# A change to a kernel

A Trainium2 kernel in Tile for eight cores. Each change is traced through the code before it is run; then its result is given, and at the end why.

## The inputs

From the reference program:

~~~python
D_MODEL = 1024
BATCH = 1
SEQ = 2048
DEPTH = 1
N_META = 16
GRID_W = 64
HEAD_DIM = 128
N_Q_HEADS = 4
N_KV_HEADS = 2
Q_GROUP = N_Q_HEADS // N_KV_HEADS
ATTN_W = N_Q_HEADS * HEAD_DIM
KV_W = N_KV_HEADS * HEAD_DIM
N_FOURIER_GROUPS = 4
FOURIER_GROUP_W = 128
FOURIER_W = N_FOURIER_GROUPS * FOURIER_GROUP_W
MIX_W = ATTN_W + FOURIER_W
IN_PROJ_W = ATTN_W + 2 * KV_W + FOURIER_W
D_FF = 4 * D_MODEL
Q_BLOCK = 128
ROPE_THETA = 10000.0
ROPE_AXIS_DIM = HEAD_DIM // 2
RMS_EPS = 1e-6
kernel_name = 'hymba_axial_gqa_fnet_encoder_block'
_drawn_inputs = setup_float32
def setup_float32(seed: int = 0) -> dict:
    key = jax.random.key(0)
    ks = jax.random.split(key, 16)
    f32 = jnp.float32
    def gain(k, shape):
        return 1.0 + 0.02 * jax.random.normal(k, shape, f32)
    x = jax.random.normal(ks[0], (BATCH, SEQ, D_MODEL), f32)
    meta_tokens = jax.random.normal(ks[1], (N_META, D_MODEL), f32)
    g_mix = gain(ks[2], (DEPTH, D_MODEL))
    w_in = jax.random.normal(ks[3], (DEPTH, D_MODEL, IN_PROJ_W), f32) * D_MODEL ** -0.5
    g_q = gain(ks[4], (DEPTH, HEAD_DIM))
    g_k = gain(ks[5], (DEPTH, HEAD_DIM))
    w_fourier = jax.random.normal(ks[6], (DEPTH, N_FOURIER_GROUPS, FOURIER_GROUP_W, FOURIER_GROUP_W), f32) * FOURIER_GROUP_W ** -0.5
    g_attn_out = gain(ks[7], (DEPTH, ATTN_W))
    g_fourier_out = gain(ks[8], (DEPTH, FOURIER_W))
    w_out = jax.random.normal(ks[9], (DEPTH, MIX_W, D_MODEL), f32) * MIX_W ** -0.5
    g_mlp = gain(ks[10], (DEPTH, D_MODEL))
    w_up = jax.random.normal(ks[11], (DEPTH, D_MODEL, D_FF), f32) * D_MODEL ** -0.5
    w_down = jax.random.normal(ks[12], (DEPTH, D_FF, D_MODEL), f32) * D_FF ** -0.5
    g_final = gain(ks[13], (D_MODEL,))
    return {'x': x, 'meta_tokens': meta_tokens, 'g_mix': g_mix, 'w_in': w_in, 'g_q': g_q, 'g_k': g_k,
            'w_fourier': w_fourier, 'g_attn_out': g_attn_out, 'g_fourier_out': g_fourier_out, 'w_out': w_out,
            'g_mlp': g_mlp, 'w_up': w_up, 'w_down': w_down, 'g_final': g_final}
def setup_float32(seed=0):
    import zlib
    import numpy as np
    out = dict(_drawn_inputs(seed))
    spreads = {}
    factors = {'g_q': 5.227,
     'g_k': 4.577,
     'g_attn_out': 5.432,
     'g_fourier_out': 5.578,
     'g_mlp': 3.862,
     'g_final': 2.742}
    for name, (base, spread) in spreads.items():
        noise = np.random.default_rng([zlib.crc32(name.encode()), seed]).standard_normal(out[name].shape)
        drawn = base * np.exp(spread * noise) if base else spread * noise
        out[name] = __import__('jax').numpy.asarray(drawn.astype(out[name].dtype))
    for name, factor in factors.items():
        out[name] = (out[name] * factor).astype(out[name].dtype)
    return out
def setup_inputs():
    return {k: jnp.asarray(v).astype(jnp.bfloat16) for k, v in setup_float32(0).items()}
~~~

## The kernel

This version passes the check below. Parts that the changes do not touch are left out, as marked.

~~~python
import math
import numpy as np
import concourse.bass as bass
from concourse import mybir
from concourse.replica_groups import CoreAddress, get_dma_mask_from_physical, logical_to_physical_core_id
BF = mybir.dt.bfloat16
F16 = mybir.dt.float16
F32 = mybir.dt.float32
AF = mybir.ActivationFunctionType
OP = mybir.AluOpType
AX = mybir.AxisListType
L = 2064
NM = 16
TOK = 256
EPS = 1e-6
KB = 1024
def input_shard_spec():
    return {
        "x": (None, ("core_a", "core_b", "hbm"), None),
        "w_fourier": (None, ("core_a", "core_b"), None, None),
    }
def _route(src, dst):
    s_, d_ = logical_to_physical_core_id(src), logical_to_physical_core_id(dst)
    a = CoreAddress.from_physical(d_)
    return (a.rid, a.pnc), get_dma_mask_from_physical(s_, d_)
def _rope_tables():
    inv = 10000.0 ** (-np.arange(0, 64, 2, dtype=np.float64) / 64)
    def tab(row, col):
        ar = inv[:, None] * row[None, :]
        ac = inv[:, None] * col[None, :]
        ang = np.concatenate([ar, ar, ac, ac], 0)
        return np.cos(ang), np.sin(ang)
    mc, ms = tab(np.full((NM,), -1.0), np.arange(NM, dtype=np.float64))
    real = np.zeros((8, 128, 2, TOK), np.float16)
# ... lines 35 to 38 left out
    meta = np.stack([mc, ms], 1).astype(np.float16)
    return real, meta
def _dft_tables():
    main = np.zeros((2, 128, 2, 2, 4, 264))
# ... lines 43 to 46 left out
    for h in range(2):
        for par in range(2):
            k = 512 * h + 2 * np.arange(264) + par
            ang = 2 * np.pi * ((l[:, None] * k[None, :]) % L) / L
            for a, f in ((0, np.cos), (1, np.sin)):
                m = f(ang) * wt[:, None]
                main[h, :, a, par] = m[:512].reshape(4, 128, 264).transpose(1, 0, 2)
                left[h, :, a, par] = m[512:]
    return main.astype(np.float16).reshape(2, 128, 4224), left.astype(np.float16).reshape(2, 5, 1056)
def _small_consts():
    n = np.arange(128)
    ident = np.eye(128)
    R = np.zeros((128, 128))
    for d in range(128):
        if (d % 64) < 32:
            R[d + 32, d] = -1.0
        else:
            R[d - 32, d] = 1.0
    ang = 2 * np.pi * np.outer(n, n) / 128
    s = 1.0 / math.sqrt(128.0)
    return np.concatenate([ident, R, np.cos(ang) * s, np.sin(ang) * s], 1).astype(np.float16)
def kernel(tc, ins, outs):
    nc = tc.nc
    E = mybir.EngineType
    with tc.manual_schedule(engines={E.PE, E.SP, E.Pool}):
        _body(tc, nc, ins, outs)
def _body(tc, nc, ins, outs):
# ... lines 74 to 80 left out
    def after(inst, dep):
        tc.add_manual_dep(
            inst.ins, dep.ins.name,
            mybir.DependencyInfo(mybir.DependencyClass.Sync, mybir.DependencyReason.DATA),
            reason="paced load")
# ... lines 86 to 91 left out
    GR = [list(range(8))]
    SC = 1.0 / math.sqrt(128.0)
    with tc.sbuf_pool(name="main", bufs=1) as pool, \
            tc.psum_pool(name="ps", bufs=1) as psp, \
            nc.allow_low_precision(reason="fp16/bf16 operands with fp32 accumulation"):
        def T(off, shape, dt, name):
            return pool.tile(shape, dt, name=name, tag=name, offset=int(off))
        def P(bank, shape, dt, name, off=0):
            return psp.tile(shape, dt, name=name, tag=name, offset=int(bank * 2048 + off))
        wup = [T(i * 8 * KB, [128, 8, 512], BF, f"wup{i}") for i in range(8)]
        wkv = T(64 * KB, [128, 8, 512], BF, "wkv")
        wu = T(72 * KB, [128, 8, 512], BF, "wu")
        wq = T(80 * KB, [128, 8, 512], BF, "wq")
        dft = T(88 * KB, [128, 2, 2, 4, 264], F16, "dft")
        dfl = T(88 * KB + 8448, [5, 2, 2, 264], F16, "dfl")
        fe = T(99 * KB, [128, 1034], F16, "fe")
        fo = T(99 * KB + 2080, [128, 1034], F16, "fo")
        kva = [T(107 * KB + b * 8256, [128, 8, 516], F16, f"kva{b}") for b in range(2)]
        usend = T(123.5 * KB, [128, 8, 256], F16, "usend")
        um = T(127.5 * KB, [128, 16], F16, "um")
        B2 = 144 * KB
        ulr = T(B2, [128, 2048], F16, "ulr")
        tt = T(B2 + 4160, [128, 2, 2, 4, 128], F16, "tt")
        ttl = T(B2 + 8256, [5, 2, 2, 128], F16, "ttl")
        xT = T(B2 + 9280, [128, 8, 272], F16, "xT")
        B3 = 160 * KB
        xfq = [T(B3 + b * 4128, [128, 4, 257], F32, f"xf{b}") for b in range(2)]
        xb = T(B3 + 8256, [128, 2, 1024], BF, "xb")
        B3b = B3 + 8256 + 4096
        kvm = [T(B3b + b * 1056, [128, 516], F16, f"kvm{b}") for b in range(2)]
        QT = T(B3b + 2112, [128, 4, 256], F16, "QT")
        B4 = B3b + 2112 + 2048
        ysend = T(B4, [128, 8, 256], F16, "ysend")
        yall = T(B4 + 4 * KB, [128, 8, 256], F16, "yall")
        PT = [T(B4 + 8 * KB + i * 2 * KB, [128, 2, 512], BF, f"PT{i}") for i in range(4)]
        aT = T(B4 + 16 * KB, [128, 4, 256], F16, "aT")
        yT = T(B4 + 18 * KB, [128, 4, 256], F16, "yT")
        B5 = B4 + 20 * KB
        cst = T(B5, [128, 544], F16, "cst")
        tabs = T(B5 + 1088, [128, 2, 272], F16, "tabs")
        idb = T(B5 + 2176, [128, 128], BF, "idb")
        onb = T(B5 + 2432, [128, 128], BF, "onb")
        gst = T(B5 + 2688, [16, 128], BF, "gst")
        gT = T(B5 + 2944, [128, 26], F32, "gT")
        wf = T(B5 + 3072, [128, 128], BF, "wf")
        AB = T(B5 + 3328, [128, 2, 128], F16, "AB")
        gfin = T(B5 + 3840, [128, 1024], BF, "gfin")
        kmeta = T(B5 + 5888, [128, 2, 16], F16, "kmeta")
        gsq = T(B5 + 5952, [128, 2], BF, "gsq")
        sm = T(B5 + 5984, [128, 64], F32, "sm")
        vmeta = T(B5 + 6240, [16, 2, 130], F16, "vmeta")
        xm = T(B5 + 6784, [16, 1024], BF, "xm")
        oall = T(B5 + 8832, [128, 4, 2, 128], F16, "oall")
        ob_ = [oall[:, :, b, :] for b in range(2)]
        jk = T(123.5 * KB, [128, 512], BF, "jk")
        gst1 = T(B5 + 11008, [8, 128], BF, "gst1")
        gqk = T(B5 + 11264, [2, 128], BF, "gqk")
        flg = T(B5 + 10880, [128, 16], F32, "flg")
        flgb = T(B5 + 10944, [128, 1], BF, "flgb")
        flgi = T(B5 + 10976, [1, 1], mybir.dt.int32, "flgi")
        B6 = 128 * KB
        junk = T(B6 + 7 * KB + 512, [128, 512], BF, "junk")
        hn = T(B6 + 2 * KB, [128, 2, 1024], F16, "hn")
        hnm = T(B6 + 6 * KB, [16, 1024], F16, "hnm")
        ident = cst[:, 0:128]
        Rm = cst[:, 128:256]
        Cc = cst[:, 256:384]
        Sc = cst[:, 384:512]
        def queue_behind(inst, dep):
            tc.add_manual_dep(inst.ins, dep.ins.name,
                              mybir.DependencyInfo(mybir.DependencyClass.NoSync, mybir.DependencyReason.DATA),
                              reason="queue order")
        xv = x_d.rearrange("(b p) d -> p b d", p=128)
        nc.sync.dma_start(out=xb[:, 0], in_=xv[:, 0])
        nc.scalar.dma_start(out=xb[:, 1], in_=xv[:, 1])
        nc.gpsimd.dma_start(out=xm[:], in_=ins["meta_tokens"][:, :])
        nc.sync.dma_start(out=gst1[0:8, :], in_=ins["g_mix"][0].rearrange("(k p) -> k p", p=128))
        nc.sync.dma_start(out=cst[:, 0:128], in_=d_cst[:, 0:128])
        nc.sync.dma_start(out=wkv[:, :, 0:256], in_=w_in[:, :, 512:768])
        nc.gpsimd.dma_start(out=gqk[0:1, :], in_=ins["g_q"][:, :])
        nc.gpsimd.dma_start(out=gqk[1:2, :], in_=ins["g_k"][:, :])
        nc.sync.dma_start(out=wkv[:, :, 256:512], in_=w_in[:, :, 768:1024])
        nc.sync.dma_start(out=cst[:, 128:544], in_=d_cst[:, 128:544])
        pid = nc.sync.partition_id()
        nc.sync.dma_start(out=tabs[:, :, 0:256], in_=d_rope[bass.ds(pid, 1), :, :].rearrange("o p (a t) -> p (o a) t", a=2))
        for q in range(2):
            nc.sync.dma_start(out=wq[:, 4 * q:4 * q + 4, :], in_=w_in[:, 4 * q:4 * q + 4, 0:512])
        nc.gpsimd.dma_start(out=gst[0:4, :], in_=ins["g_attn_out"][0].rearrange("(k p) -> k p", p=128))
        nc.gpsimd.dma_start(out=gst[4:8, :], in_=ins["g_fourier_out"][0].rearrange("(k p) -> k p", p=128))
        nc.gpsimd.dma_start(out=gst[8:16, :], in_=ins["g_mlp"][0].rearrange("(k p) -> k p", p=128))
        for q in range(2):
            nc.sync.dma_start(out=wu[:, 4 * q:4 * q + 4, :], in_=w_in[:, 4 * q:4 * q + 4, 1024:1536])
        nc.sync.dma_start(out=wf[:], in_=ins["w_fourier"][0, 0])
        pid_v = nc.vector.partition_id()
        pid_t = nc.tensor.partition_id()
        nc.vector.memset(sm[:], 0.0)
        epsT = sm[:, 63:64]
        nc.vector.memset(epsT, EPS)
        nc.scalar.activation(sm[:, 62:63], epsT, AF.Abs_reciprocal_sqrt, bias=epsT, scale=1.0)
        warm = T(B6, [128, 512], BF, "warm")
        nc.vector.memset(onb[:], 1.0)
        nc.vector.memset(warm[:], 0.0)
        pw = P(5, [128, 512], F32, "pw")
        for _ in range(6):
            nc.tensor.matmul(pw[:], onb[:], warm[:], start=True, stop=True)
        for b in range(2):
            nc.vector.memset(kvm[b][:, 256:516].rearrange("p (a f) -> p a f", f=130)[:, :, 128:130], 1.0)
        nc.vector.memset(vmeta[:, :, 128:130], 1.0)
        nc.vector.tensor_copy(out=idb[:], in_=ident)
        def rstd(dst, ss, n, p=128):
            nc.scalar.activation(dst, ss, AF.Abs_reciprocal_sqrt, bias=epsT[0:p], scale=1.0 / n)
        junkv = T(B6 + 9 * KB + 512, [128, 512], BF, "junkv")
        def x_stats(b):
            nc.scalar.activation(junk[:], xb[:, b, 0:512], AF.Square, accum_out=sm[:, b:b + 1])
            hb_ = sm[:, 12 + b:13 + b]
            nc.vector.scalar_tensor_tensor(out=junkv[:], in0=xb[:, b, 512:1024], scalar=1.0 / 1024, in1=xb[:, b, 512:1024],
                                           op0=OP.mult, op1=OP.mult, accum_out=hb_)
            nc.vector.tensor_scalar(out=hb_, in0=hb_, scalar1=EPS, scalar2=None, op0=OP.add)
            return nc.scalar.activation(sm[:, 4 + b:5 + b], sm[:, b:b + 1], AF.Abs_reciprocal_sqrt, bias=hb_, scale=1.0 / 1024)
        junk1 = T(B6 + 10 * KB + 512, [128, 1024], BF, "junk1")
        rstd0 = x_stats(0)
        for q in range(2):
            cs = slice(512 * q, 512 * q + 512)
            nc.vector.tensor_scalar(out=hn[:, 0, cs], in0=xb[:, 0, cs], scalar1=sm[:, 4:5], scalar2=None, op0=OP.mult)
        sq1 = nc.scalar.activation(junk1[:], xb[:, 1, :], AF.Square, accum_out=sm[:, 1:2])
        queue_behind(sq1, rstd0)
        nc.scalar.activation(sm[:, 5:6], sm[:, 1:2], AF.Abs_reciprocal_sqrt, bias=epsT, scale=1.0 / 1024)
        hn1 = nc.scalar.activation(hn[:, 1, :], xb[:, 1, :], AF.Copy, scale=sm[:, 5:6])
        pg = P(7, [128, 8], BF, "pg")
        nc.tensor.transpose(pg[:], gst1[:], idb[0:8, 0:8])
# ... lines 222 to 224 left out
        junkm = T(B6 + 7 * KB + 512, [16, 1024], BF, "junkm")
        queue_behind(nc.scalar.activation(junkm[:], xm[:], AF.Square, accum_out=sm[0:16, 2:3]), hn1)
        rstd(sm[0:16, 6:7], sm[0:16, 2:3], 1024, 16)
        nc.vector.tensor_scalar(out=hnm[:], in0=xm[:], scalar1=sm[0:16, 6:7], scalar2=None, op0=OP.mult)
        def x_trans(b):
            px = [P(q, [128, 4, 128], F16, f"px{b}{q}") for q in range(2)]
            for k in range(8):
                nc.tensor.transpose(px[k // 4][:, k % 4, :], hn[:, b, k * 128:(k + 1) * 128], ident)
            for q in range(2):
                ks = slice(4 * q, 4 * q + 4)
                nc.vector.tensor_tensor(out=xT[:, ks, b * 128:128 + b * 128], in0=px[q][:],
                                        in1=g_mix[:, ks].unsqueeze(2).to_broadcast([128, 4, 128]), op=OP.mult)
        x_trans(0)
        pxm = P(0, [128, 8, 16], F16, "pxm")
        def meta_transpose():
            for k in range(8):
                nc.tensor.transpose(pxm[:, k, :], hnm[:, k * 128:(k + 1) * 128], ident[0:16, 0:16])
            nc.vector.tensor_tensor(out=xT[:, :, 256:272], in0=pxm[:],
                                    in1=g_mix.unsqueeze(2).to_broadcast([128, 8, 16]), op=OP.mult)
        nshift = sm[:, 10:11]
        def shift_of_gains():
            pgq = P(7, [128, 2], BF, "pgq")
            nc.tensor.transpose(pgq[:], gqk[:], idb[0:2, 0:2])
            nc.vector.tensor_copy(out=gT[:, 8:10], in_=pgq[:])
            nc.vector.tensor_tensor(out=gsq[:], in0=gT[:, 8:10], in1=gT[:, 8:10], op=OP.mult)
        def shift_of_gains2():
            pgs = P(7, [128, 2], F32, "pgs")
            nc.tensor.matmul(pgs[:], onb[:], gsq[:], start=True, stop=True)
            nc.vector.memset(sm[:, 11:12], 0.5)
            nc.vector.tensor_copy(out=sm[:, 8:10], in_=pgs[:])
            nc.vector.tensor_scalar(out=nshift, in0=sm[:, 8:9], scalar1=sm[:, 9:10], scalar2=1.0 / (128.0 * 128.0), op0=OP.mult, op1=OP.mult)
            nc.gpsimd.tensor_tensor(out=nshift, in0=nshift, in1=sm[:, 11:12], op=OP.pow)
            nc.vector.tensor_scalar(out=nshift, in0=nshift, scalar1=-4.0, scalar2=None, op0=OP.mult)
        rhs_ = {}
        rope_end = {}
        def st_(n):
            return 4 * n
        def rope_a(pp, n, g, idx, base):
            qg = T(base, [128, 2, n], F16, f"qg{idx}")
            sq = T(base + st_(n), [128, 2, n], BF, f"sq{idx}")
            nc.scalar.activation(sq[:], pp[:], AF.Square)
            nc.scalar.activation(qg[:], pp[:], AF.Copy, scale=g)
            return qg, sq, base
        def rope_b(st, n, tab, outs_, idx, pr, ps):
            qg, sq, base = st
            rh = T(base + 2 * st_(n), [128, 2, n], F16, f"rh{idx}")
            rhs_[idx] = rh
            t2 = T(base + 3 * st_(n), [128, 2, n], F16, f"t2{idx}")
            for j in range(2):
                nc.tensor.matmul(ps[:, j, :], onb[:], sq[:, j, :], start=True, stop=True)
            for j in range(2):
                nc.tensor.matmul(pr[:, j, :], Rm, qg[:, j, :], start=True, stop=True)
            nc.scalar.activation(rh[:], ps[:], AF.Abs_reciprocal_sqrt, bias=epsT, scale=1.0 / 128)
            cosb = tab[:, 0:1, :].to_broadcast([128, 2, n])
            sinb = tab[:, 1:2, :].to_broadcast([128, 2, n])
            nc.vector.tensor_tensor(out=t2[:], in0=pr[:], in1=sinb, op=OP.mult)
            nc.vector.tensor_tensor(out=qg[:], in0=qg[:], in1=cosb, op=OP.mult)
            nc.vector.tensor_tensor(out=qg[:], in0=qg[:], in1=t2[:], op=OP.add)
            for o_, sl in outs_:
                rope_end[idx] = nc.vector.tensor_tensor(out=o_, in0=qg[:, :, sl], in1=rh[:, :, sl], op=OP.mult)
        ka = {}
        def kproj(b, between=None):
            n = 128 + 16 * b
            pk = P(2 + b, [128, 2, n], F32, f"pk{b}")
            for j in range(2):
                for k in range(8):
                    if between is not None and (j, k) == (1, 0):
                        between()
                    nc.tensor.matmul(pk[:, j, :], wkv[:, k, j * 128:(j + 1) * 128], xT[:, k, b * 128:b * 128 + n],
                                     start=(k == 0), stop=(k == 7))
            ka[b] = rope_a(pk, n, g_k, b, B6 + 10 * KB + b * 2 * KB)
        def vproj(b):
            pv = P(4 + b, [128, 256], F32, f"pv{b}")
            for k in range(8):
                nc.tensor.matmul(pv[:], xT[:, k, b * 128:128 + b * 128], wkv[:, k, 256:512],
                                 start=(k == 0), stop=(k == 7))
            nc.scalar.activation(kvm[b][:, 256:516].rearrange("p (a f) -> p a f", f=130)[:, :, 0:128], pv[:].rearrange("p (j d) -> p j d", j=2), AF.Copy)
        def krope(b):
            kb_ = kvm[b][:, 0:256].rearrange("p (j t) -> p j t", j=2)
            if b == 0:
                kp = P(6, [128, 2, 2, 128], F32, "kp0")
                rope_b(ka[0], 128, tabs[:, :, 0:128], [(kb_, slice(0, 128))], 0, kp[:, 0], kp[:, 1])
            else:
                pr = P(7, [128, 2, 144], F32, "kpr1")
                ps = P(2, [128, 2, 144], F32, "kps1")
                rope_b(ka[1], 144, tabs[:, :, 128:272], [(kb_, slice(0, 128)), (kmeta[:], slice(128, 144))], 1, pr, ps)
        pu = [P(2 + q, [128, 2, 256], F32, f"pu{q}") for q in range(2)]
        us = usend[:].rearrange("p (g h) t -> p g h t", h=2)
        def uproj(g, ks=range(8)):
            for k in ks:
                nc.tensor.matmul(pu[g // 2][:, g % 2, :], wu[:, k, g * 128:(g + 1) * 128], xT[:, k, 0:256],
                                 start=(k == 0), stop=(k == 7))
        def u_out(q):
            gs = slice(2 * q, 2 * q + 2)
            queue_behind(nc.vector.tensor_copy(out=us[:, gs, 0, :], in_=pu[q][:]), rope_end[3])
            nc.vector.tensor_copy(out=us[:, gs, 1, :], in_=us[:, gs, 0, :])
        q_st = {}
        def qproj(q, between=None):
            pq = P(q, [128, 2, 256], F32, f"pq{q}")
            for j in range(2):
                h = 2 * q + j
                if j == 1 and between is not None:
                    between()
                for k in range(8):
                    nc.tensor.matmul(pq[:, j, :], wq[:, k, h * 128:(h + 1) * 128], xT[:, k, 0:256],
                                     start=(k == 0), stop=(k == 7))
            q_st[q] = rope_a(pq, 256, g_q, 2 + q, q * 4 * KB)
        def qrope(q):
            pr = P(4 + 2 * q, [128, 2, 256], F32, f"qpr{q}")
            ps = P(5 + 2 * q, [128, 2, 256], F32, f"qps{q}")
            rope_b(q_st[q], 256, tabs[:, :, 0:256], [(QT[:, 2 * q:2 * q + 2, :], slice(0, 256))], 2 + q, pr, ps)
        nc.vector.tensor_copy(out=tabs[:, :, 256:272], in_=cst[:, 512:544].rearrange("p (a t) -> p a t", a=2))
        kproj(0, lambda: (shift_of_gains(), x_trans(1)))
        vproj(0)
# ... lines 339 to 354 left out
        for k in range(8):
            nc.tensor.matmul(pum[:], wu[:, k, bass.ds((pid_t // 2) * 128, 128)], xT[:, k, 256:272], start=(k == 0), stop=(k == 7))
        nc.scalar.activation(um[:], pum[:], AF.Copy)
        nc.scalar.activation(sm[:, 12:13], rhs_[3][:, 0, 0:1], AF.Exp)
        fd = T(80 * KB, [128, 2, 2, 520], F16, "fd")
        fold_end = [None]
        def folds():
            for dst, op in ((fe, OP.add), (fo, OP.subtract)):
                nc.vector.tensor_tensor(out=dst[:, 16:1033], in0=ulr[:, 0:1017], in1=ulr[:, 1016:2033][:, ::-1], op=op)
                nc.vector.tensor_tensor(out=dst[:, 1:16], in0=um[:, 1:16], in1=ulr[:, 2033:2048][:, ::-1], op=op)
                queue_behind(nc.vector.tensor_tensor(out=dst[:, 0:1], in0=um[:, 0:1], in1=um[:, 0:1], op=op), rope_end[3])
            for a, src in ((0, fe), (1, fo)):
                for par in range(2):
                    op = OP.add if (a + par) % 2 == 0 else OP.subtract
                    fold_end[0] = nc.vector.tensor_tensor(out=fd[:, a, par, 0:517], in0=src[:, 0:517], in1=src[:, 516:1033][:, ::-1], op=op)
        def f_ttl():
            ptl = P(6, [5, 2, 2, 128], F32, "ptl")
            for a in range(2):
                for par in range(2):
                    nc.tensor.matmul(ptl[:, a, par, :], fd[:, a, par, 512:517], AB[:, a, :], start=True, stop=True)
            nc.vector.tensor_copy(out=ttl[:], in_=ptl[:])
        def f_tt(a, par):
            pt_ = P(7 - par, [128, 4, 128], F32, f"pT{a}{par}")
            for lt in range(4):
                nc.tensor.matmul(pt_[:, lt, :], fd[:, a, par, lt * 128:(lt + 1) * 128], AB[:, a, :], start=True, stop=True)
            nc.vector.tensor_copy(out=tt[:, a, par], in_=pt_[:])
        ls = 1.0 / math.sqrt(float(L))
        P_ = T(72 * KB, [128, 2, 264], F32, "Psb")
        D_ = T(75 * KB, [128, 528], F16, "Dsb")
        M_ = T(77 * KB, [128, 528], F16, "Msb")
        yf = ysend[:].rearrange("p s t -> p (s t)")
        def f_pq(par, a):
            pp = P(7 - a, [128, 264], F32, f"pPQ{a}{par}")
            for lt in range(4):
                nc.tensor.matmul(pp[:], tt[:, a, par, lt, :], dft[:, a, par, lt, :], start=(lt == 0), stop=False)
            nc.tensor.matmul(pp[:], ttl[:, a, par, :], dfl[:, a, par, :], start=False, stop=True)
            if a == 0:
                nc.vector.tensor_scalar(out=P_[:, par, :], in0=pp[:], scalar1=ls, scalar2=None, op0=OP.mult)
            else:
                for dst, sg in ((D_, -ls), (M_, ls)):
                    nc.vector.scalar_tensor_tensor(out=dst[:].rearrange("p (i r) -> p r i", r=2)[:, par, :], in0=pp[:], scalar=sg,
                                                   in1=P_[:, par, :], op0=OP.mult, op1=OP.add)
        def f_send():
            nc.vector.tensor_copy(out=yf[:, 0:512], in_=D_[:, 16:528])
            nc.vector.tensor_copy(out=yf[:, 512:1024], in_=D_[:, 16:528])
            nc.vector.tensor_copy(out=yf[:, 1024:1536], in_=M_[:, 1:513][:, ::-1])
            nc.vector.tensor_copy(out=yf[:, 1536:2048], in_=yf[:, 1024:1536])
            with tc.collective(replica_groups=GR, shared_outs=[yall[:]], sems=1) as cc:
                (recv,) = cc.sems
                inc = cc.remote_dma_broadcast_einops(yall[:], ysend[:], remote_sem=recv, rearrange="R p S f -> S p R f")
                cc.wait_inc(recv, inc, acquire=[yall[:]])
        def k_tile(t, j):
            if t == 16:
                return kmeta[:, j, :]
            return kva[t // 8][:, t % 8, j * 128:(j + 1) * 128]
        def v_tile(t, j, n=129):
            if t == 16:
                return vmeta[:, j, 0:n]
            return kva[t // 8][:, t % 8, 256 + j * 130:256 + j * 130 + n]
        groups = [(2 * i, 2 * i + 1) for i in range(8)] + [(16,)]
        marks = {}
        accs = [None, None]
        def scores(b, gi):
            ps = P(6 if 9 * b + gi == 1 else 0 if 9 * b + gi == 0 else 2 * ((9 * b + gi + 1) % 2), [128, 2, 512], F32, f"s{b}_{gi}")
            pt = PT[(9 * b + gi) % 4]
            m = 16 if groups[gi][0] == 16 else 128
            for i, t in enumerate(groups[gi]):
                for j in range(2):
                    mm = nc.tensor.matmul(ps[0:m, i, j * 256:(j + 1) * 256].rearrange("p (h q) -> p h q", h=2),
                                          k_tile(t, j), QT[:, 2 * j:2 * j + 2, b * 128:(b + 1) * 128],
                                          start=True, stop=True)
            marks[(b, gi)] = mm
            n = len(groups[gi])
            nc.scalar.activation(pt[0:m, 0:n, :], ps[0:m, 0:n, :], AF.Exp, bias=nshift[0:m], scale=SC)
        def pvmm(b, gi):
            if gi == 0:
                accs[b] = P(4, [128, 4, 256], F32, f"acc{b}")
            pt = PT[(9 * b + gi) % 4]
            m = 16 if groups[gi][0] == 16 else 128
            for i, t in enumerate(groups[gi]):
                for h in range(4):
                    nc.tensor.matmul(accs[b][:, h, 0:129], pt[0:m, i, h * 128:(h + 1) * 128], v_tile(t, h // 2),
                                     start=(t == 0 and h % 2 == 0), stop=(t == 16), skip_group_check=True)
        def normalize(b):
            acc = accs[b]
            lsum = sm[:, 16 + 4 * b:20 + 4 * b]
            nc.vector.tensor_copy(out=lsum.unsqueeze(2), in_=acc[:, :, 128:129])
            if b == 1:
                okl = flg[:, 0:8]
                nc.vector.tensor_scalar(out=okl, in0=sm[:, 16:24], scalar1=1e-22, scalar2=None, op0=OP.is_ge)
                nc.vector.tensor_scalar(out=flg[:, 8:16], in0=sm[:, 16:24], scalar1=1e30, scalar2=None, op0=OP.is_le)
                nc.vector.tensor_tensor(out=okl, in0=okl, in1=flg[:, 8:16], op=OP.mult)
                nc.vector.tensor_reduce(out=flgb[:], in_=okl, axis=AX.X, op=OP.min)
            rl = sm[:, 24 + 4 * b:28 + 4 * b]
            nc.vector.reciprocal(out=rl, in_=lsum)
            nc.vector.tensor_tensor(out=ob_[b], in0=acc[:, :, 0:128],
                                    in1=rl.unsqueeze(2).to_broadcast([128, 4, 128]), op=OP.mult)
        def attn_post(b, bank, tag=""):
            nc.scalar.activation(jk[:].rearrange("p (h d) -> p h d", h=4), ob_[b], AF.Square, accum_out=sm[:, 32 + b:33 + b])
            pt_ = P(bank, [128, 4, 128], F16, f"pat{tag}{b}")
            for h in range(4):
                nc.tensor.transpose(pt_[:, h, :], ob_[b][:, h, :], ident)
            nc.vector.tensor_tensor(out=aT[:, :, b * 128:(b + 1) * 128], in0=pt_[:],
                                    in1=g_at.unsqueeze(2).to_broadcast([128, 4, 128]), op=OP.mult)
        wo = T(128 * KB, [128, 8, 1024], BF, "wo")
        pieces = []
        def bulk(dst, src):
            ld = nc.sync.dma_start(out=dst, in_=src)
            after(ld, pieces[-3] if len(pieces) >= 3 else marks[(0, 2)])
            pieces.append(ld)
        fill = {(0, 6): [f_ttl, lambda: f_tt(0, 0)], (0, 7): [lambda: f_tt(0, 1)], (0, 8): [lambda: f_tt(1, 0)]}
        with tc.collective(replica_groups=GR, shared_outs=[kva[0][:], kva[1][:]], sems=2) as cc:
            incs = [cc.remote_dma_broadcast_einops(kva[b][:], kvm[b][:], remote_sem=cc.sems[b], repeat="R p f -> S p R f")
                    for b in range(2)]
            for s_, i_, t_ in zip(cc.sems, incs, kva):
                cc.wait_inc(s_, i_, acquire=[t_[:]])
        uproj(2)
        pab = P(6, [128, 2, 128], F32, "pab")
        nc.tensor.matmul(pab[:, 0, :], Cc, wf[:], start=True, stop=True)
        nc.tensor.matmul(pab[:, 1, :], Sc, wf[:], start=True, stop=True)
        nc.scalar.activation(AB[:], pab[:, 0:2, :], AF.Copy)
        uproj(3, range(4))
        scores(0, 0)
        uproj(3, range(4, 8))
        u_out(1)
        scores(0, 1)
        with tc.collective(replica_groups=GR, shared_outs=[ulr[:]], sems=1) as cc:
            inc = cc.remote_dma_broadcast_einops(ulr[:].rearrange("p (r t) -> p r t", r=8), usend[:],
                                                 remote_sem=cc.sems[0], rearrange="R p S f -> S p R f")
            cc.wait_inc(cc.sems[0], inc, acquire=[ulr[:]])
        folds()
        def vmeta_part(half):
            if half == 0:
                vm_ps.append(P(7, [16, 256], F32, "pvm"))
            for k in range(4 * half, 4 * half + 4):
                nc.tensor.matmul(vm_ps[0][:], xT[:, k, 256:272], wkv[:, k, 256:512], start=(k == 0), stop=(k == 7))
            if half == 1:
                vc = nc.vector.tensor_copy(out=vmeta[:, :, 0:128], in_=vm_ps[0][:].rearrange("p (j d) -> p j d", j=2))
                queue_behind(vc, fold_end[0])
        vm_ps = []
        for gi in range(2, 9):
            if gi == 4:
                vmeta_part(0)
            if gi == 6:
                vmeta_part(1)
            pvmm(0, gi - 2)
            scores(0, gi)
            for f in fill.get((0, gi), []):
                f()
        dft_src = d_dft[bass.ds(pid % 2, 1), :, :].rearrange("o p (a r t k) -> p (o a) r t k", a=2, r=2, t=4)
        for a in range(2):
            bulk(dft[:, a], dft_src[:, a])
        bulk(dfl[:], d_dfl[bass.ds(pid % 2, 1), :, :].rearrange("o p (a r k) -> p (o a) r k", a=2, r=2))
        for q in (2, 3, 0, 1):
            bulk(wo[:, 2 * q:2 * q + 2, :], w_o[:, 2 * q:2 * q + 2, :])
        for i in range(8):
            for q in range(2):
                bulk(wup[i][:, 4 * q:4 * q + 4, :], w_up[:, 4 * q:4 * q + 4, i * 512:(i + 1) * 512])
        nc.sync.dma_start(out=gfin[:], in_=ins["g_final"][:].unsqueeze(0).to_broadcast([128, 1024]))
        pvmm(0, 7)
# ... lines 515 to 540 left out
        nc.vector.tensor_copy(out=ysel[:].unsqueeze(2),
                              in_=yall[:].rearrange("p (g h) t -> p g h t", h=2)[:, :, bass.ds(hsel, 1), :])
        nc.vector.tensor_tensor(out=ysq[:], in0=ysel[:], in1=ysel[:], op=OP.mult)
        nc.vector.tensor_tensor(out=yT[:], in0=ysel[:], in1=g_fo.unsqueeze(2).to_broadcast([128, 4, 256]), op=OP.mult)
        def half_proj(dst, src, k0, b, hf):
            for k in range(4):
                nc.tensor.matmul(dst, src[:, k, b * 128:(b + 1) * 128], wo[:, k0 + k, hf * 512:(hf + 1) * 512],
                                 start=(k == 0), stop=(k == 3))
        pfs = {}
        def fpart(b, hf):
            if hf == 0:
                pfs[b] = P(2 - 2 * b, [128, 2, 512], F32, f"pf{b}")
            half_proj(pfs[b][:, hf, :], yT, 4, b, hf)
        def fadd(b):
            if True:
                nc.vector.scalar_tensor_tensor(out=xfq[b][:, :, 0:256], in0=pfs[b][:].rearrange("p a (i c) -> p (a i) c", i=2), scalar=rf[:, b:b + 1],
                                               in1=xb[:, b, :].rearrange("p (q c) -> p q c", q=4), op0=OP.mult, op1=OP.add)
# ... lines 558 to 564 left out
        nc.vector.memset(sm[:, 60:62], -0.5)
        nc.vector.tensor_scalar(out=rf, in0=pssf[:].rearrange("p b o -> p (b o)"), scalar1=1.0 / 512, scalar2=EPS, op0=OP.mult, op1=OP.add)
        nc.gpsimd.tensor_tensor(out=rf, in0=rf, in1=sm[:, 60:62], op=OP.pow)
        pvmm(1, 7)
        fpart(0, 0)
        pvmm(1, 8)
        normalize(1)
        fpart(0, 1)
        fadd(0)
        fpart(1, 0)
        pfl = P(7, [1, 1], F32, "pfl")
        nc.tensor.matmul(pfl[:], flgb[:], onb[:, 0:1], start=True, stop=True)
        nc.vector.tensor_copy(out=flgi[:], in_=pfl[:])
        attn_post(1, 6)
        fpart(1, 1)
        flag = nc.values_load(flgi[0:1, 0:1], min_val=0, max_val=128)
        def redo_with_max():
            pf_ = T(80 * KB, [128, 2064], BF, "fb_p")
            ptf = T(84.5 * KB, [128, 17, 128], BF, "fb_pt")
            qv = QT[:].rearrange("p h t -> p (h t)")
            ov = oall[:].rearrange("p h b d -> p (h b d)")
            with tc.For_i(0, 8) as i:
                j = i // 4
                sA = P(4, [128, 2048], F32, "fb_s")
                sav = P(2, [128, 160], F32, "fb_m")
                sB, av = sav[:, 0:16], sav[:, 16:145]
                q_ = qv[:, bass.ds(i * 128, 128)]
                for t in range(16):
                    nc.tensor.matmul(sA[:, t * 128:(t + 1) * 128], q_, kva[t // 8][:, t % 8, bass.ds(j * 128, 128)],
                                     start=True, stop=True)
                nc.tensor.matmul(sB, q_, kmeta[:].rearrange("p j t -> p (j t)")[:, bass.ds(j * 16, 16)], start=True, stop=True)
                nc.vector.tensor_reduce(out=sm[:, 50:51], in_=sA[:], axis=AX.X, op=OP.max)
                nc.vector.tensor_reduce(out=sm[:, 51:52], in_=sB, axis=AX.X, op=OP.max)
                nc.vector.tensor_tensor(out=sm[:, 52:53], in0=sm[:, 50:51], in1=sm[:, 51:52], op=OP.max)
                nc.vector.tensor_scalar(out=sm[:, 53:54], in0=sm[:, 52:53], scalar1=-SC, scalar2=None, op0=OP.mult)
                nc.scalar.activation(pf_[:, 0:2048], sA[:], AF.Exp, bias=sm[:, 53:54], scale=SC)
                nc.scalar.activation(pf_[:, 2048:2064], sB, AF.Exp, bias=sm[:, 53:54], scale=SC)
                for c in range(3):
                    n = 8 if c < 2 else 1
                    m = 128 if c < 2 else 16
                    pt_ = P(3, [128, 8, 128], BF, f"fb_t{c}")
                    for u in range(n):
                        t = 8 * c + u
                        nc.tensor.transpose(pt_[0:m, u, :], pf_[:, t * 128:t * 128 + m], idb[:])
                    nc.vector.tensor_copy(out=ptf[0:m, 8 * c:8 * c + n, :], in_=pt_[0:m, 0:n, :])
                for t in range(17):
                    if t == 16:
                        v_ = vmeta[:].rearrange("p j f -> p (j f)")[:, bass.ds(j * 130, 129)]
                    else:
                        v_ = kva[t // 8][:, t % 8, bass.ds(j * 130 + 256, 129)]
                    nc.tensor.matmul(av, ptf[0:(16 if t == 16 else 128), t, :], v_, start=(t == 0), stop=(t == 16))
                nc.vector.reciprocal(out=sm[:, 54:55], in_=av[:, 128:129])
                nc.vector.tensor_scalar(out=ov[:, bass.ds(i * 128, 128)], in0=av[:, 0:128], scalar1=sm[:, 54:55], scalar2=None, op0=OP.mult)
            for b in range(2):
                attn_post(b, 3, "fb")
# ... lines 620 to 627 left out
        def apart(b, hf):
            pa = P((6 + hf) if b == 0 else (4 + hf), [128, 512], F32, f"pa{b}{hf}")
            half_proj(pa[:], aT, 0, b, hf)
            xh = xfq[b][:, 2 * hf:2 * hf + 2, 0:256]
            nc.vector.scalar_tensor_tensor(out=xh, in0=pa[:].rearrange("p (i c) -> p i c", i=2), scalar=ra[:, b:b + 1],
                                           in1=xh, op0=OP.mult, op1=OP.add)
            nc.scalar.activation(hb[b][:, hf * 512:(hf + 1) * 512].rearrange("p (i c) -> p i c", i=2), xh, AF.Copy)
        def mtrans(b, hf):
            pm = P(2 - 2 * b + hf, [128, 4, 128], BF, f"pm{b}{hf}")
            for k in range(4):
                kk = hf * 4 + k
                nc.tensor.transpose(pm[:, k, :], hb[b][:, kk * 128:(kk + 1) * 128], idb[:])
            nc.vector.tensor_tensor(out=mT[:, hf * 4:hf * 4 + 4, b * 128:(b + 1) * 128], in0=pm[:],
                                    in1=g_ml[:, hf * 4:hf * 4 + 4].unsqueeze(2).to_broadcast([128, 4, 128]), op=OP.mult)
        hT = T(B2, [128, 32, 256], BF, "hT")
        ups = {}
        UB = [6, 4, 0, 2]
        def up(f4, bs):
            if f4 not in ups:
                ups[f4] = P(UB[f4 % 4], [128, 4, 256], F32, f"up{f4}")
            pu_ = ups[f4]
            c = slice(bs[0] * 128, (bs[-1] + 1) * 128)
            for i in range(4):
                for k in range(8):
                    nc.tensor.matmul(pu_[:, i, c], wup[f4][:, k, i * 128:(i + 1) * 128], mT[:, k, c],
                                     start=(k == 0), stop=(k == 7), skip_group_check=True)
        def act2(f4):
            rr = T(B4 + (f4 % 2) * 2 * KB, [128, 4, 256], BF, f"rr{f4}")
            nc.scalar.activation(rr[:], ups[f4][:], AF.Relu)
            nc.vector.tensor_tensor(out=hT[:, 4 * f4:4 * f4 + 4, :], in0=rr[:], in1=rr[:], op=OP.mult)
# ... lines 658 to 663 left out
        def r2_of(b):
            ss = sm[:, 40 + b:41 + b]
            nc.scalar.activation(jk3[:].rearrange("p (q c) -> p q c", q=4), xfq[b][:, :, 0:256], AF.Square, accum_out=ss)
            nc.vector.tensor_scalar(out=ss, in0=ss, scalar1=1.0 / 1024, scalar2=EPS, op0=OP.mult, op1=OP.add)
            nc.vector.reciprocal(out=sm[:, 42 + b:43 + b], in_=ss)
            nc.vector.tensor_copy(out=xfq[b][:, :, 256:257], in_=sm[:, 42 + b:43 + b].unsqueeze(1).to_broadcast([128, 4, 1]))
# ... lines 670 to 683 left out
        CH = [(0, 1), (128, 2), (192, 4), (224, 4)]
# ... lines 685 to 703 left out
        for i, (t0, c) in enumerate(CH):
            n = 128 // c
            if i == 3:
                gall.append(T(32 * KB, [32, 8, 1024], BF, "gall3"))
            else:
                gall.append(T(gall_off[i], [128, 8, 1024 // c], BF, f"gall{i}"))
            if c == 1:
                xs.append(xfq[0])
                continue
            x_ = T(xs_off[i], [128, 4 // c, 257], F32, f"xs{i}")
            for q in range(c):
                nc.sync.dma_start(out=x_[q * n:(q + 1) * n], in_=xfq[1][t0 - 128:t0 - 128 + n, q * 4 // c:(q + 1) * 4 // c, :])
            xs.append(x_)
        for f4 in range(2, 8):
            up(f4, [0, 1])
            act2(f4)
        xg = T(B4 + 16 * KB, [128, 256], F32, "xg")
        def down(i, hook=None):
# ... lines 722 to 726 left out
            for j, (u0, u1) in enumerate(pieces_):
                po = P([6, 4, 0, 2][i] + j, [128, 256 * (u1 - u0)], F32, f"po{i}{j}")
                for f in range(32):
                    if f == 12 and j == 0 and hook is not None:
                        hook()
                    for q in range(c):
                        nc.tensor.matmul(po[q * n:(q + 1) * n, :], hT[:, f, t0:t0 + n],
                                         wdn[f // 4][:, f % 4, q * w + u0 * 256:q * w + u1 * 256],
                                         start=(f == 0), stop=(f == 31), skip_group_check=True)
                if i == 3:
                    nc.vector.scalar_tensor_tensor(out=x_[:, 0, 0:256], in0=po[:], scalar=x_[:, 0, 256:257],
# ... lines 738 to 747 left out
        OB_OFF = [0, 2 * KB, 3 * KB, 3 * KB + 512]
        def final(i):
# ... lines 750 to 757 left out
            else:
                pss = P([6, 4, 0, 2][i] + 1, [128, 1], F32, f"pss{i}")
                nc.tensor.matmul(pss[:], msum[c][:].rearrange("p c n -> p (c n)"), acc[:, 0:1], start=True, stop=True)
                rstd(ro, pss[:], 1024)
            o_ = T(B4 + 8 * KB + OB_OFF[i], [128, u, 256], BF, f"ob{i}")[:]
            if i == 3:
                nc.vector.tensor_scalar(out=o_[:, 0, :], in0=xg[:], scalar1=ro, scalar2=None, op0=OP.mult)
                return o_.rearrange("p u d -> p (u d)")
            nc.vector.scalar_tensor_tensor(out=o_, in0=x_[:, :, 0:256], scalar=ro,
                                           in1=gfs[c][:].rearrange("p (u d) -> p u d", d=256), op0=OP.mult, op1=OP.mult)
            return o_.rearrange("p u d -> p (u d)")
        ov_ = outs[0][0].rearrange("(r n) d -> n r d", r=8)
        def store(i, own=None, rs=slice(1, 8)):
            t0, c = CH[i]
            n, w = 128 // c, 1024 // c
            dst = outs[0][0].rearrange("(r n) (q w) -> q n r w", r=8, q=c)[:, t0:t0 + n]
            if own is not None:
                nc.sync.dma_start(out=dst[:, :, 0, :], in_=own)
            elif i == 3:
                nc.sync.dma_start(out=ov_[t0:t0 + n, rs, :], in_=gall[3][:, rs, :])
            else:
                for q in range(c):
                    nc.sync.dma_start(out=dst[q, :, rs, :], in_=gall[i][q * n:(q + 1) * n, rs])
# ... lines 781 to 785 left out
        with tc.collective(replica_groups=GR, shared_outs=[g_[:] for g_ in gall], sems=5) as cc:
            for arm in tc.SwitchCoreId([mybir.EngineType.Pool, mybir.EngineType.SP, mybir.EngineType.Activation], n=128):
                r = arm.logical % 8
                if r == 0:
# ... lines 790 to 796 left out
                    cc.wait_inc(cc.sems[3], 4 * sum(bits[:3]), acquire=[gall[3][:, 1:4, :]])
                    store(3, rs=slice(1, 4))
                    cc.wait_inc(cc.sems[4], 4 * sum(bits[3:]), acquire=[gall[3][:, 4:8, :]])
                    store(3, rs=slice(4, 8))
# ... lines 801 to 808 left out
~~~

## The check

Each version is built for the chip and then run in the instruction-level simulator with its race detector on. The run must end, and the outputs must be finite and agree with the reference within bounds. A version can fail by a data race, a semaphore race, a deadlock, NaN or inf, wrong values, a read of memory that it has not written, or a refusal by the build. The simulator fills memory that was never written with NaN and refuses most reads of bytes that still belong to an earlier tile. Tile gives a tile its slot at its first write; tiles of one tag take their slots in the order in which the code first writes them, while other ready work may be reordered; a deadlock over slots is found when the kernel is built.

## Change 1, to the kernel above

~~~diff
--- before.py
+++ after.py
@@ -113,7 +113,7 @@
         ulr = T(B2, [128, 2048], F16, "ulr")
         tt = T(B2 + 4160, [128, 2, 2, 4, 128], F16, "tt")
         ttl = T(B2 + 8256, [5, 2, 2, 128], F16, "ttl")
-        xT = T(B2 + 9280, [128, 8, 272], F16, "xT")
+        xT = T(B2 + 9280, [128, 8, 288], F16, "xT")
         B3 = 160 * KB
         xfq = [T(B3 + b * 4128, [128, 4, 257], F32, f"xf{b}") for b in range(2)]
         xb = T(B3 + 8256, [128, 2, 1024], BF, "xb")
@@ -136,7 +136,8 @@
         wf = T(B5 + 3072, [128, 128], BF, "wf")
         AB = T(B5 + 3328, [128, 2, 128], F16, "AB")
         gfin = T(B5 + 3840, [128, 1024], BF, "gfin")
-        kmeta = T(B5 + 5888, [128, 2, 16], F16, "kmeta")
+        kmeta = T(127.5 * KB + 64, [128, 2, 32], F16, "kmeta")
+        vm4 = T(127.5 * KB + 192, [128, 130], F16, "vm4")
         gsq = T(B5 + 5952, [128, 2], BF, "gsq")
         sm = T(B5 + 5984, [128, 64], F32, "sm")
         vmeta = T(B5 + 6240, [16, 2, 130], F16, "vmeta")
@@ -196,7 +197,9 @@
             nc.tensor.matmul(pw[:], onb[:], warm[:], start=True, stop=True)
         for b in range(2):
             nc.vector.memset(kvm[b][:, 256:516].rearrange("p (a f) -> p a f", f=130)[:, :, 128:130], 1.0)
-        nc.vector.memset(vmeta[:, :, 128:130], 1.0)
+        nc.vector.memset(vm4[:, 128:130], 1.0)
+        nc.vector.memset(kmeta[:, :, 16:32], 0.0)
+        nc.vector.memset(xT[:, :, 272:288], 0.0)
         nc.vector.tensor_copy(out=idb[:], in_=ident)
         def rstd(dst, ss, n, p=128):
             nc.scalar.activation(dst, ss, AF.Abs_reciprocal_sqrt, bias=epsT[0:p], scale=1.0 / n)
@@ -307,7 +310,7 @@
             else:
                 pr = P(7, [128, 2, 144], F32, "kpr1")
                 ps = P(2, [128, 2, 144], F32, "kps1")
-                rope_b(ka[1], 144, tabs[:, :, 128:272], [(kb_, slice(0, 128)), (kmeta[:], slice(128, 144))], 1, pr, ps)
+                rope_b(ka[1], 144, tabs[:, :, 128:272], [(kb_, slice(0, 128)), (kmeta[:, :, 0:16], slice(128, 144))], 1, pr, ps)
         pu = [P(2 + q, [128, 2, 256], F32, f"pu{q}") for q in range(2)]
         us = usend[:].rearrange("p (g h) t -> p g h t", h=2)
         def uproj(g, ks=range(8)):
@@ -414,7 +417,23 @@
         groups = [(2 * i, 2 * i + 1) for i in range(8)] + [(16,)]
         marks = {}
         accs = [None, None]
+        def scores_meta(b):
+            n_ = 9 * b + 8
+            ps = P(2 * ((n_ + 1) % 2), [128, 128], F32, f"sm_{b}")
+            for g in range(4):
+                mm = nc.tensor.matmul(ps[32 * g:32 * g + 32, :], kmeta[:, g // 2, :], QT[:, g, b * 128:(b + 1) * 128],
+                                      start=True, stop=True, skip_group_check=True)
+            marks[(b, 8)] = mm
+            nc.scalar.activation(PT[n_ % 4][:, 0, 0:128], ps[:], AF.Exp, bias=nshift, scale=SC)
+        def pvmm_meta(b):
+            pt = PT[(9 * b + 8) % 4]
+            for h in range(4):
+                rows = slice(32 * h, 32 * h + 16)
+                nc.tensor.matmul(accs[b][:, h, 0:129], pt[rows, 0, 0:128], vm4[rows, 0:129],
+                                 start=False, stop=True, skip_group_check=True)
         def scores(b, gi):
+            if gi == 8:
+                return scores_meta(b)
             ps = P(6 if 9 * b + gi == 1 else 0 if 9 * b + gi == 0 else 2 * ((9 * b + gi + 1) % 2), [128, 2, 512], F32, f"s{b}_{gi}")
             pt = PT[(9 * b + gi) % 4]
             m = 16 if groups[gi][0] == 16 else 128
@@ -427,6 +446,8 @@
             n = len(groups[gi])
             nc.scalar.activation(pt[0:m, 0:n, :], ps[0:m, 0:n, :], AF.Exp, bias=nshift[0:m], scale=SC)
         def pvmm(b, gi):
+            if gi == 8:
+                return pvmm_meta(b)
             if gi == 0:
                 accs[b] = P(4, [128, 4, 256], F32, f"acc{b}")
             pt = PT[(9 * b + gi) % 4]
@@ -485,11 +506,14 @@
         folds()
         def vmeta_part(half):
             if half == 0:
-                vm_ps.append(P(7, [16, 256], F32, "pvm"))
+                vm_ps.append(P(7, [128, 128], F32, "pvm"))
             for k in range(4 * half, 4 * half + 4):
-                nc.tensor.matmul(vm_ps[0][:], xT[:, k, 256:272], wkv[:, k, 256:512], start=(k == 0), stop=(k == 7))
+                for g in range(4):
+                    nc.tensor.matmul(vm_ps[0][32 * g:32 * g + 32, :], xT[:, k, 256:288],
+                                     wkv[:, k, 256 + g // 2 * 128:384 + g // 2 * 128], start=(k == 0), stop=(k == 7),
+                                     skip_group_check=True)
             if half == 1:
-                vc = nc.vector.tensor_copy(out=vmeta[:, :, 0:128], in_=vm_ps[0][:].rearrange("p (j d) -> p j d", j=2))
+                vc = nc.vector.tensor_copy(out=vm4[:, 0:128], in_=vm_ps[0][:])
                 queue_behind(vc, fold_end[0])
         vm_ps = []
         for gi in range(2, 9):
@@ -583,6 +607,11 @@
             ptf = T(84.5 * KB, [128, 17, 128], BF, "fb_pt")
             qv = QT[:].rearrange("p h t -> p (h t)")
             ov = oall[:].rearrange("p h b d -> p (h b d)")
+            vps = P(0 + 3, [16, 256], F32, "fb_vm")
+            for k in range(8):
+                nc.tensor.matmul(vps[:], xT[:, k, 256:272], wkv[:, k, 256:512], start=(k == 0), stop=(k == 7))
+            nc.vector.memset(vmeta[:, :, 128:130], 1.0)
+            nc.vector.tensor_copy(out=vmeta[:, :, 0:128], in_=vps[:].rearrange("p (j d) -> p j d", j=2))
             with tc.For_i(0, 8) as i:
                 j = i // 4
                 sA = P(4, [128, 2048], F32, "fb_s")
@@ -592,7 +621,7 @@
                 for t in range(16):
                     nc.tensor.matmul(sA[:, t * 128:(t + 1) * 128], q_, kva[t // 8][:, t % 8, bass.ds(j * 128, 128)],
                                      start=True, stop=True)
-                nc.tensor.matmul(sB, q_, kmeta[:].rearrange("p j t -> p (j t)")[:, bass.ds(j * 16, 16)], start=True, stop=True)
+                nc.tensor.matmul(sB, q_, kmeta[:].rearrange("p j t -> p (j t)")[:, bass.ds(j * 32, 16)], start=True, stop=True)
                 nc.vector.tensor_reduce(out=sm[:, 50:51], in_=sA[:], axis=AX.X, op=OP.max)
                 nc.vector.tensor_reduce(out=sm[:, 51:52], in_=sB, axis=AX.X, op=OP.max)
                 nc.vector.tensor_tensor(out=sm[:, 52:53], in0=sm[:, 50:51], in1=sm[:, 51:52], op=OP.max)
~~~

### Trace

1. Hunks in order.
- `xT` goes from [128, 8, 272] to [128, 8, 288] F16, at B2 + 9280.
- `kmeta` moves to 127.5 KB + 64 with 32 columns per kv head. New `vm4` [128, 130] F16 sits at 127.5 KB + 192.
- The `vmeta` ones memset is replaced by memsets of `vm4[:, 128:130]`, `kmeta[:, :, 16:32]` and `xT[:, :, 272:288]`.
- `krope(1)` writes `kmeta[:, :, 0:16]`.
- New `scores_meta` uses PSUM bank 2 (b = 0) or 0 (b = 1), and `PT`. New `pvmm_meta` adds into `accs[b]`, banks 4 and 5. `scores` and `pvmm` divert gi = 8 to them.
- `vmeta_part` fills a [128, 128] F32 tile in bank 7 and copies it to `vm4`.
- `redo_with_max` builds `vmeta` itself, in bank 3, and indexes `kmeta` with stride 32.

2. Addresses. `xT` holds 8*288*2 = 4608 bytes, so it spans B2 + 9280 to B2 + 13888, below B3 = B2 + 16384. `usend` ends at 123.5 KB + 4096 = 127.5 KB. `um` takes offsets 0 to 32 there, `kmeta` 64 to 192 (2*32*2 = 128 bytes), `vm4` 192 to 452. All end below 128 KB, where `warm` and `wo` start. The printed tiles do not collide; tiles declared in left-out lines cannot be checked.

3. Is every byte of the widened operands written? `kmeta` columns 0:16 come from `rope_b`'s last multiply, [128, 2, 16] against slice(128, 144), and 16:32 from the memset. `xT` columns 256:272 come from `meta_transpose`, and 272:288 from the memset. `vm4[:, 0:128]` comes from the copy of all 128 partitions of `vm_ps[0]`, and its ones column from the memset. No NaN fill enters here.

4. `scores_meta(0)`: n_ = 8, bank 2*(9 % 2) = 2. For g = 0, the stationary operand `kmeta[:, 0, :]` is [128, 32], the moving operand `QT[:, 0, 0:128]` is [128, 128], and the output is partitions 0:32. For g = 3 it is `kmeta[:, 1, :]`, output 96:128. Four column tiles write one bank. Could the four `start=True` flags clear each other? The Trainium skill's PSUM page limits the cleared region to one bank by the quadrants written, and each g writes its own quadrant. Different column tiles may also access one bank together on disjoint partitions. This closes. For b = 1, n_ = 17 gives bank 0, matching the old formula.

5. The activation reads all 128 partitions, all written by the four matmuls. Rows 32g+16 to 32g+31 are scores against zero keys, so they become exp(nshift), finite. `nshift` is `sm[:, 10:11]`, written on every partition. The output `PT[8 % 4][:, 0, 0:128]` supplies rows 32h to 32h+15 to the next stage; the padding rows are not read.

6. `vmeta_part`. For k = 0, g = 0..3 each start a group in their own quadrant of bank 7; middle k such as 4 accumulate; k = 7 stops. The interleaving is safe because the quadrants differ. `wkv` columns 256:384 serve g = 0, 1 and 384:512 serve g = 2, 3, matching `vm4` row block h holding V of head h // 2. The values and softmax denominators are right arithmetically.

7. `pvmm_meta(0)`. The lines are `rows = slice(32 * h, 32 * h + 16)` and a matmul of `pt[rows, 0, 0:128]` with `vm4[rows, 0:129]` into `accs[b][:, h, 0:129]`, `start=False`. By hand:
- h = 0: rows 0:16, row tile 0, bank 4, bytes 0 to 516.
- h = 1: rows 32:48, row tile 32, bank 4, bytes 1024 to 1540.
- h = 2: rows 64:80, row tile 64, bank 5.
- h = 3: rows 96:112, row tile 96, bank 5.

Each head occupies 256*4 = 1024 bytes, so two heads share a 2 KiB bank. All four outputs cover 128 partitions, hence all quadrants of their bank. The has_written bits were set by earlier key tiles, so accumulation itself is right.

8. Does anything keep h = 0 and h = 1 from accessing bank 4 together? The replaced path read `pt[0:m, ...]` from partition 0 for every h, so all four heads used the same row tile. Now neighbouring matmuls use disjoint row groups. The Trainium skill's TensorE page says small-K matmuls at 32-aligned partitions run concurrently, about 4 ns apart; ordered starts and ends do not separate their streams. Each streams 129 columns. The PSUM page says different row tiles cannot access one bank at the same time, that the ISA does not prevent it, and that software must synchronise them. It reports a collision error from four fp32 columns per matmul upward.

9. Is there any synchronisation between the two? They are consecutive instructions in one TensorE queue, writing one PSUM tile, `accs[b]`, at disjoint columns. Tile gives two TensorE instructions queue order only, which is explicitly not enough across row tiles. `skip_group_check=True` adds no wait. The hazard repeats for h = 2 and h = 3 in bank 5. Between h = 1 and h = 2 the banks differ. It recurs for b = 1. This is an unordered PSUM bank conflict.

10. Fallback. `vps` takes bank 3, formerly the upper half of `pf0`, read earlier by `fadd(0)`. Its eight matmuls have M = 16, N = 256; then `vmeta` gets ones and values before the loop reads it. `bass.ds(j * 32, 16)` selects columns 0:16 or 32:48 of flattened `kmeta`, the real keys. Whether a left-out tile has taken over the bytes of `wkv` at 64 KB by then cannot be seen. `xT` is not overwritten by the printed `hT` until after this point.

11. Weighing. Shapes, padding, initialisation and column tiling close. The conflict in step 9 follows from printed lines and occurs on the main path, at `pvmm(0, 8)`, before the fallback. The remaining doubt is whether the detector models concurrent row tiles of the same engine. The fallback's late read of `wkv` is a lesser, unseen risk. The forecast is a race: a PSUM bank conflict between h = 0 and h = 1 in `pvmm_meta`.

Verdict before the run: it fails with a data race (chance of passing: 27 in 100).

### Result

The version failed with a data race.

~~~text
concourse.bass_interp.WorkerRaceCondition: Worker process crashed during simulation: 1 (exit code 1), 2 (exit code 1), 3 (exit code 1), 4 (exit code 1), 5 (exit code 1), 6 (exit code 1), 7 (exit code 1), 8 (exit code 1)
Worker 1 raised bass_rust.PsumBankConflict: PSUM bank conflict (core 0): PE WRITE(acc0_522) and the earlier PE WRITE(acc0_522) both use PSUM bank 4, partitions 0-31, and nothing orders them: the earlier instruction is PE instruction #668 and engine PE is only synchronized with PE instructions through #624. PSUM collision: two Tensor Engine matmuls from different row tiles (stationary operands at SBUF partitions 0 and 32, tiling mode 32x128) write the same PSUM bank quadrant (partitions 0-127 and 0-127) without ordering. The PE array runs different row tiles of one tiling mode concurrently; on  [cut]
Prior Instruction I-730 :  PE Matmult out=[dt.float32@acc0_522_set:[[1024, 128], [1, 129]]] in=[dt.float16@vm4_149_set:[[130, 16], [1, 129]], dt.bfloat16@PT0_133_set:[[1024, 16], [1, 128]]] start_tensor_calc=False stop_tensor_calc=True tile_size=(32, 128) tile_position=(0, 0) ldweights=False  layer=timed_kernel
Current Instruction I-731 :  PE Matmult out=[dt.float32@acc0_522_set+256:[[1024, 128], [1, 129]]] in=[dt.float16@vm4_149_set+4160:[[130, 16], [1, 129]], dt.bfloat16@PT0_133_set+32768:[[1024, 16], [1, 128]]] start_tensor_calc=False stop_tensor_calc=True tile_size=(32, 128) tile_position=(32, 0) ldweights=False  layer=timed_kernel
Prior Instruction Traceback:
File "kernel.py", line 72, in kernel
_body(tc, nc, ins, outs)
File "kernel.py", line 542, in _body
pvmm(0, 8)
File "kernel.py", line 450, in pvmm
return pvmm_meta(b)
File "kernel.py", line 432, in pvmm_meta
nc.tensor
~~~

## Trying a fix

Steps 7 to 9 found it: I-730 (h = 0, row tile 0) and I-731 (h = 1, row tile 32) write `acc0` in bank 4; PE is synchronized only through #624, before #668. Each bank needs one row tile. The message is cut. Heads 2 and 3 repeat it.

~~~diff
--- before.py
+++ after.py
@@ -138,5 +138,5 @@
         gfin = T(B5 + 3840, [128, 1024], BF, "gfin")
         kmeta = T(127.5 * KB + 64, [128, 2, 32], F16, "kmeta")
-        vm4 = T(127.5 * KB + 192, [128, 130], F16, "vm4")
+        vm4 = T(B5 + 6240, [128, 2, 130], F16, "vm4")
         gsq = T(B5 + 5952, [128, 2], BF, "gsq")
         sm = T(B5 + 5984, [128, 64], F32, "sm")
@@ -198,5 +198,7 @@
         for b in range(2):
             nc.vector.memset(kvm[b][:, 256:516].rearrange("p (a f) -> p a f", f=130)[:, :, 128:130], 1.0)
-        nc.vector.memset(vm4[:, 128:130], 1.0)
+        nc.vector.memset(vm4[:], 0.0)
+        for g in range(4):
+            nc.vector.memset(vm4[32 * g:32 * g + 16, g % 2, 128:130], 1.0)
         nc.vector.memset(kmeta[:, :, 16:32], 0.0)
         nc.vector.memset(xT[:, :, 272:288], 0.0)
@@ -429,6 +431,6 @@
             pt = PT[(9 * b + 8) % 4]
             for h in range(4):
-                rows = slice(32 * h, 32 * h + 16)
-                nc.tensor.matmul(accs[b][:, h, 0:129], pt[rows, 0, 0:128], vm4[rows, 0:129],
+                rows = slice(64 * (h // 2), 64 * (h // 2) + 64)
+                nc.tensor.matmul(accs[b][:, h, 0:129], pt[rows, 0, 0:128], vm4[rows, h % 2, 0:129],
                                  start=False, stop=True, skip_group_check=True)
         def scores(b, gi):
@@ -514,6 +516,8 @@
                                      skip_group_check=True)
             if half == 1:
-                vc = nc.vector.tensor_copy(out=vm4[:, 0:128], in_=vm_ps[0][:])
-                queue_behind(vc, fold_end[0])
+                for g in range(4):
+                    rows = slice(32 * g, 32 * g + 16)
+                    vc = nc.vector.tensor_copy(out=vm4[rows, g % 2, 0:128], in_=vm_ps[0][rows, :])
+                    queue_behind(vc, fold_end[0])
         vm_ps = []
         for gi in range(2, 9):
~~~

Heads 0 and 1 use only row tile 0 in bank 4, heads 2 and 3 only row tile 64 in bank 5. Zeros in `vm4` cancel the other head and the padding, denominators included. `vm4` takes 520 bytes at B5 + 6240, which `vmeta` claims only in the fallback, after `pvmm(1, 8)`. The risks are that handover and a fault hidden behind the first one; a pass is likelier. Chance of passing: 80 in 100.

The patched version passed the check.

The patch cures the fault: no bank of `accs[b]` now sees two row tiles of one mode. It was not run on a chip. Four row tiles in `pvmm_meta` become two; the packed scores stay. "Each bank needs one row tile" is too strong: ordering the two writes would also do. The run does not show whether the fallback, with its handover from `vm4` to `vmeta`, executed, and tests no hunk alone.

## Why change 1 failed

The deciding rule stands in the Trainium skill's PSUM page and in the message: different row tiles of one tiling mode may not write one bank × quadrant unordered, and queue order does not separate them. In the passing kernel the four heads all read from partition 0, one row tile.

A chip would be harmed too: the skill page measured error 1004 for such writes at four or more columns; here there are 129.

The trace in hindsight. Steps 7 to 9 decided it, and they hold. The doubt in step 11, whether the detector models concurrent row tiles of one engine, is settled: it does. The doubt in step 10 about the bytes of `wkv` during the fallback rests on left-out lines; the patch leaves that read alone, and the passing run does not show whether the fallback executed. Step 2's remark on tiles declared in left-out lines rests on those lines in the same way. The patched version keeps `kmeta` and the wider `xT` at their addresses and passes, but it moves `vm4`, so the old bytes of `vm4` were exercised only until the failing run stopped. The failing run stopped before the conflicts in bank 5 and for b = 1; the patch removes them as well.

To carry over. When a change slices a contraction so that matmuls of one tiling mode take different row tiles, check that those that can run together write different PSUM banks or different quadrants, or that a wait orders them; disjoint columns of one bank are not enough, and TensorE queue order does not help.
